# A change to a kernel

A Trainium2 kernel in raw Bass. Each change is traced through the code before it is run; then its result is given, and at the end why.

## The inputs

From the reference program:

~~~python
D_MODEL = 1024
BATCH = 1
SEQ = 128
DEPTH = 2
DEC_BATCH = 1
DEC_SEQ = 128
PAST_LEN = 128
GRID_W = 64
N_EVEN = (DEPTH + 1) // 2
N_ODD = DEPTH // 2
POOL_WINDOWS = (2, 4, 8, 16)
POOL_GROUPS = 4
POOL_GROUP_DIM = D_MODEL // 8
POOL_DIM = POOL_GROUPS * POOL_GROUP_DIM
HEAD_DIM = 64
N_Q_HEADS = (D_MODEL // 2) // HEAD_DIM
N_KV_HEADS = 2
Q_PER_KV = N_Q_HEADS // N_KV_HEADS
Q_DIM = N_Q_HEADS * HEAD_DIM
KV_DIM = N_KV_HEADS * HEAD_DIM
ATTN_WINDOW = 128
ATTN_BLOCK = 128
ATTN_SCALE = HEAD_DIM ** -0.5
ROPE_BASE = 10000.0
ROPE_AXIS_DIM = HEAD_DIM // 2
IN_AB = POOL_DIM + Q_DIM + 2 * KV_DIM
MIX_AB = POOL_DIM + Q_DIM
CONV_DIM = D_MODEL
CONV_WIDTH = 31
N_GROUPS = 4
EXPERTS_PER_GROUP = 4
N_EXPERTS = N_GROUPS * EXPERTS_PER_GROUP
TOP_K_IN_GROUP = 2
EXPERT_HIDDEN = D_MODEL // 2
EPS = 1e-6
NEG_BIG = -1e30
kernel_name = "hybrid_pool_swa_conformer_hmoe_dit_step"
~~~

The reference program's inputs, by name, type and shape:

~~~text
x_prompt: float32 [1, 128, 1024]
x_sample: float32 [1, 128, 1024]
cache_k: float32 [1, 1, 128, 2, 64]
cache_v: float32 [1, 1, 128, 2, 64]
c: float32 [1, 1024]
c_ctx: float32 [1024]
w_ada: float32 [2, 1024, 6144]
b_ada: float32 [2, 6144]
norm_mix_g: float32 [2, 1024]
norm_ffn_g: float32 [2, 1024]
w_in_ab: float32 [1, 1024, 1280]
pool_w: float32 [1, 4, 128, 128]
pool_scale: float32 [1, 512]
attn_sink: float32 [1, 8]
w_out_ab: float32 [1, 1024, 1024]
conv_w1: float32 [1, 1024, 2048]
conv_b1: float32 [1, 2048]
conv_dw: float32 [1, 31, 1024]
conv_dw_b: float32 [1, 1024]
conv_ln_g: float32 [1, 1024]
conv_ln_b: float32 [1, 1024]
conv_w2: float32 [1, 1024, 1024]
conv_b2: float32 [1, 1024]
router_grp: float32 [2, 1024, 4]
router_exp: float32 [2, 4, 1024, 4]
moe_w1: float32 [2, 16, 1024, 512]
moe_w3: float32 [2, 16, 1024, 512]
moe_w2: float32 [2, 16, 512, 1024]
final_g: float32 [1024]
~~~

## The kernel

This version passes the check below. Parts that the changes do not touch are left out, as marked.

~~~python
from contextlib import ExitStack
import numpy as np
import concourse.bass as bass
from concourse import mybir
P = 128
ALU = mybir.AluOpType
ACT = mybir.ActivationFunctionType
F32 = mybir.dt.float32
AX = mybir.AxisListType
D = 1024
DC = D // P
TG = 128
NT = 2 * TG
HD = 64
NH = 8
NE = 16
FF = 512
FC = FF // P
EPS = 1e-6
SCALE = HD ** -0.5
TAPS = 31
HALF = TAPS // 2
UL = TG + 2 * HALF
WINDOWS = (2, 4, 8, 16)
APAD = 8
AL = TG + 2 * APAD
PE_CHUNKS = (0, 7)
DVE_CHUNKS = ((1, 2, 3), (4, 5, 6))
UNROLL = 3
DIAGS = 16
BLOCK = 8
SLOTS = 6
PAIRS = NE // 2
CAP = 64
LIMITS = (CAP + 0.5, 2 * CAP + 0.5)
TW = 512
C_ID, C_ROT, C_COS, C_SIN, C_CNT, C_SEL, C_IOTA, C_UPPER = 0, 128, 256, 384, 512, 1024, 1026, 1154
C_W = 1282
V_NMIX, V_NFFN, V_FIN, V_CB1, V_DWB, V_LNG, V_LNB, V_CB2, V_PSC, V_CCTX, V_C = (
    0, 16, 32, 40, 56, 64, 72, 80, 88, 92, 100)
V_ROWS = 108
def ada_keys(l, *parts):
    return [("ada", l, 2 * p + h) for p in parts for h in range(2)]
ADA_NORM_0 = ada_keys(0, 0, 1)
ADA_PROJ_0 = ada_keys(0, 2, 3)
ADA_SOFTMAX_0 = ada_keys(0, 4)
ADA_ROUTE = (ada_keys(0, 5) + ada_keys(1, 0, 1), ada_keys(1, 5))
ADA_CONV = ada_keys(1, 2, 3, 4)
def weight_stream():
    moe = lambda l: [(k, l, 2 * i + u) for i in range(PAIRS) for k in ("w1", "w3", "w2") for u in range(2)]
    return (ADA_NORM_0 + [("in", 0, n) for n in range(3)] + ADA_PROJ_0 + ADA_SOFTMAX_0
            + [("out", 0, n) for n in range(2)] + ADA_ROUTE[0] + moe(0)
            + [("cw1", 1, n) for n in (0, 2, 1, 3)] + ADA_CONV
            + [("cw2", 1, n) for n in range(2)] + ADA_ROUTE[1] + moe(1))
STREAM = weight_stream()
ADA = {key: n for n, key in enumerate(k for k in STREAM if k[0] == "ada")}
TILE = {key: n for n, key in enumerate(STREAM)}
def backbone(nc, x_prompt, x_sample, cache_k, cache_v, c, c_ctx, w_ada, b_ada, norm_mix_g, norm_ffn_g,
# ... lines 59 to 61 left out
    with ExitStack() as ctx:
        def sb(name, shape, dt=F32):
            return ctx.enter_context(nc.sbuf_tensor(name, shape, dt))
        def sem(name):
            return ctx.enter_context(nc.semaphore(name))
        ps = ctx.enter_context(nc.psum_tensor("ps", [P, 8, 512], F32))
# ... lines 68 to 70 left out
        ps_norm = ps[:, 5, 0:NT]
# ... lines 72 to 75 left out
        ones = sb("ones", [P, P])
# ... lines 77 to 81 left out
        sq = sb("sq", [P, DC, NT])
        vec = sb("vec", [P, V_ROWS])
        bias = sb("bias", [P, 2, 48])
# ... lines 85 to 91 left out
        gain = sb("gain", [P, 2, 2, DC, 2])
# ... lines 93 to 123 left out
        upad = work[:, 0:DC * 2 * UL].rearrange("p (c g t) -> p c g t", c=DC, g=2)
# ... lines 125 to 172 left out
        mod_done = sem("mod_done")
# ... lines 174 to 177 left out
        mod_taken = sem("mod_taken")
        x_ready = [sem(f"x_ready{n}") for n in range(5)]
        sq_ready = [sem(f"sq_ready{n}") for n in range(5)]
        ss_done = [sem(f"ss_done{n}") for n in range(5)]
# ... lines 182 to 201 left out
        pooled_ready = sem("pooled_ready")
        pool_done = sem("pool_done")
        mix_ready = sem("mix_ready")
        glu_done = sem("glu_done")
        sig_ready = sem("sig_ready")
        u_ready = sem("u_ready")
        tap_done = sem("tap_done")
        conv_ready = sem("conv_ready")
        mean_done = sem("mean_done")
        mean_ready = sem("mean_ready")
        cent_ready = sem("cent_ready")
        csq_ready = sem("csq_ready")
        var_done = sem("var_done")
# ... lines 215 to 253 left out
        def wtile(key):
            w = ring[:, TILE[key] % SLOTS, :]
            return w.rearrange("p (k n) -> p k n", k=FC if key[0] == "w2" else DC)
        def landed(eng, key):
            n = TILE[key]
            eng.wait_ge(slot_full[n % SLOTS], 16 * (n // SLOTS + 1))
        def used(eng, key):
            eng.wait_ge(tiles_used, TILE[key] + 1)
        def product(eng, done, kind, l, k):
            if k % 4 < 2:
                eng.wait_ge(done, k // 4 + 1)
            else:
                used(eng, (kind, l, k // 4))
        SOURCE = {
# ... lines 268 to 273 left out
        LAST_IN = ("in", 0, 2)
        block = ctx.enter_context(nc.Block())
        @block.sync
        def _(sp):
            def load(key):
                n = TILE[key]
                src = SOURCE[key[0]](key[1], key[2])
                width = src.shape[1]
                dst = ring[:, n % SLOTS, 0:DC * width].rearrange("p (k n) -> p k n", k=DC)
                if n >= SLOTS:
                    sp.wait_ge(tiles_used, n - SLOTS + 1)
                sp.dma_start(dst, src.rearrange("(k p) n -> p k n", p=P)).then_inc(slot_full[n % SLOTS], 16)
            for g, x in enumerate((x_prompt, x_sample)):
                sp.dma_start(xtok[:, g, :], x[0]).then_inc(s_x, 16)
            sp.wait_ge(small_issued, 2)
            for key in STREAM[:TILE["w1", 0, 0]]:
                load(key)
            def load_experts(l):
                first = TILE["w1", l, 0]
                with sp.Fori(0, PAIRS) as i:
                    for j, w in enumerate((moe_w1, moe_w3, moe_w2)):
                        for u in range(2):
                            n = first + 2 * j + u
                            k = FC if j == 2 else DC
                            dst = ring[:, n % SLOTS, :].rearrange("p (k n) -> p k n", k=k)
                            src = w[l, bass.ds(i * 2 + u, 1)].rearrange("o (k p) n -> p (o k) n", p=P)
                            sp.wait_ge(tiles_used, i * 6 + (n - SLOTS + 1))
                            sp.dma_start(dst, src).then_inc(slot_full[n % SLOTS], 16)
            load_experts(0)
            for key in STREAM[TILE["w2", 0, NE - 1] + 1:TILE["w1", 1, 0]]:
                load(key)
            load_experts(1)
            for g, y in enumerate((y_prompt, y_sample)):
                sp.wait_ge(out_ready[g], 2)
                sp.dma_start(y[0], xtok[:, g, :]).then_inc(s_out, 16)
            sp.wait_ge(s_out, 64)
        @block.tensor
        def _(pe):
            def mm(out, lhsT, rhs, start=True, stop=True):
                return nc.tensor.matmul(out, lhsT, rhs, start=start, stop=stop, skip_group_check=True)
            def ada_rows(key):
                landed(pe, key)
                w = wtile(key)
                if ADA[key]:
                    pe.wait_ge(part_ready, ADA[key])
                for k in range(DC):
                    q = 32 * (k % 4)
                    last = mm(ps_part[q:q + 32, :], csil[:, k, :], w[:, k, :], k < 4, k >= 4)
                last.then_inc(tiles_used, 1)
            def ada_turn(key):
                n = ADA[key]
                pe.wait_ge(part_ready, n + 1)
                for m in range(4):
                    last = mm(ps_ada[:, 4 * key[2] + m, :], part[:, n % 2, m * P:(m + 1) * P], sel)
                last.then_inc(mod_done, 1)
            def ada(keys):
                for j, key in enumerate(keys):
                    ada_rows(key)
                    if j:
                        ada_turn(keys[j - 1])
                ada_turn(keys[-1])
            def column_sums(dst, src, ready, count, done):
                for k in range(DC):
                    pe.wait_ge(ready, count(k))
                    last = mm(dst, ones[:, :], src[:, k, :], k == 0, k == DC - 1)
                last.then_inc(done, 1)
            def norm_sums(n):
                column_sums(ps_norm, sq, sq_ready[n], lambda k: k + 1, ss_done[n])
            pe.wait_ge(s_cst, 16)
            pe.wait_ge(s_x, 32)
            for k in range(DC):
                for g in range(2):
                    last = nc.tensor.transpose(psx[:, k, g * TG:(g + 1) * TG], xtok[:, g, k * P:(k + 1) * P],
                                               ident)
# ... lines 348 to 359 left out
            pe.wait_ge(s_fill, 2)
            mm(ps[:, 4, 256:256 + NH], ones[0:1, :],
               sinkrow[0:1, :].rearrange("o (i r) -> o r i", r=2)).then_inc(s_vt, 1)
            pe.wait_ge(s_csil, 1)
            pe.wait_ge(s_prep, 1)
            norm_sums(0)
            ada(ADA_NORM_0)
            def project(key, out, ready=None):
                landed(pe, key)
                w = wtile(key)
                for m in range(4):
                    for k in range(DC):
                        if ready is not None and m == 0:
                            pe.wait_ge(ready, k + 1)
                        last = mm(out(m), w[:, k, m * P:(m + 1) * P], hT[:, k, :], k == 0, k == DC - 1)
                last.then_inc(tiles_used, 1)
            project(("in", 0, 0), lambda m: psx[:, m, :], h_ready[0])
            project(("in", 0, 1), lambda m: psx[:, 4 + m, :])
            landed(pe, LAST_IN)
            w = ring[:, TILE[LAST_IN] % SLOTS, 0:DC * 2 * P].rearrange("p (k n) -> p k n", k=DC)
# ... lines 380 to 395 left out
            for r in range(2):
                lo, hi = 64 * r, 64 * r + 64
                for i in range(4):
                    kv = (2 * i + r) // 4
                    mm(ps[:, r, i * P:(i + 1) * P], qT[lo:hi, i, 0:TG], kT[lo:hi, int(kv != r), 0:TG])
            nc_last = None
            for r in range(2):
                lo, hi = 64 * r, 64 * r + 64
                for i in range(4):
                    kv = (2 * i + r) // 4
                    at = (i % 2) * 2 * P
                    b = 2 + 2 * r + i // 2
                    mm(ps[:, b, at:at + P], qT[lo:hi, i, TG:NT], kT[lo:hi, int(kv != r), TG:NT])
                    nc_last = mm(ps[:, b, at + P:at + 2 * P], qT[lo:hi, i, TG:NT], ckT[lo:hi, int(kv != r), :])
            nc_last.then_inc(scores_done, 1)
            pe.wait_ge(mod_taken, 2)
            ada(ADA_SOFTMAX_0)
            for n in range(24):
                if n % 8 == 0:
                    pe.wait_ge(probs_ready, n // 8 + 1)
                last = nc.tensor.transpose(ps[:, n // 4, (n % 4) * P:(n % 4 + 1) * P], probs[:, n, :], ident)
                if n % 4 == 3:
# ... lines 418 to 433 left out
            for n in range(2):
# ... lines 435 to 437 left out
                for m in range(4):
                    for k in range(DC):
                        last = mm(psx[:, 4 * n + m, :], w[:, k, m * P:(m + 1) * P], mixT[:, k, :],
                                  k == 0, k == DC - 1)
                    if m == 1:
                        last.then_inc(y_done[0], 1)
                last.then_inc(tiles_used, 1)
            norm_sums(1)
            def moe(l, n):
                for k in range(DC):
                    pe.wait_ge(h_ready[n], k + 1)
                    for g in range(2):
                        last = mm(ps_logit[:, g, 0:20], hT[:, k, g * TG:(g + 1) * TG],
                                  wr[:, l, k, :], k == 0, k == DC - 1)
                last.then_inc(route_done, 1)
                for g in range(2):
                    for k in range(DC):
                        last = nc.tensor.transpose(ps[:, 2 * g + k // 4, (k % 4) * P:(k % 4 + 1) * P],
                                                   hT[:, k, g * TG:(g + 1) * TG], ident)
                        if k % 4 == 3:
                            last.then_inc(htok_done, 1)
                pe.wait_ge(mod_taken, (3, 6)[l])
                ada(ADA_ROUTE[l])
                pe.wait_ge(mask_ready, l + 1)
                mm(ps_rank[:, 0, :], upper, mask[:, 0, :])
                mm(ps_rank[:, 1, :], upper, mask[:, 1, :], True, False)
                mm(ps_rank[:, 1, :], ones[:, :], mask[:, 0, :], False, True)
                mm(ps_rank[:, 2, :], ones[:, :], mask[:, 0, :], True, False)
                mm(ps_rank[:, 2, :], ones[:, :], mask[:, 1, :], False, True).then_inc(rank_done, 1)
                pe.wait_ge(htok_ready, 4 * l + 4)
                for b in range(4):
                    mm(ps[:, b, :], zrow[0:1, 0:P], zrow[0:1, :])
                pe.wait_ge(gate_ready, l + 1)
                first = TILE["w1", l, 0]
                tiles = [first + j for j in range(6)]
                w1, w3, w2 = ([ring[:, tiles[2 * j + u] % SLOTS, :].rearrange("p (k n) -> p k n", k=k)
                               for u in range(2)] for j, k in ((0, DC), (1, DC), (2, FC)))
                with pe.Fori(0, PAIRS) as i:
                    n = i + l * PAIRS
                    def tile_landed(j):
                        pe.wait_ge(slot_full[tiles[j] % SLOTS], i * 16 + 16 * (tiles[j] // SLOTS + 1))
                    way = pe.value_load(path[0:1, bass.ds(i, 1)], min_val=0, max_val=2)
                    def compact(r, last_round):
                        pe.wait_ge(pick_ready[r], n + (l + 1 if r == 0 else 1))
                        for g in range(2):
                            last = nc.tensor.transpose(ps[:, 7, g * TG:(g + 1) * TG], pick_gate[:, g, :], ident)
# ... lines 484 to 546 left out
                    with pe.Else():
# ... lines 548 to 552 left out
                        with pe.Else():
                            pe.wait_ge(gdiag_ready, n + 1)
                            mm(ps[:, 4, :], ones[:, :], gate_diag).then_inc(gatebc_done, 1)
                            pe.wait_ge(gatebc_ready, n + 1)
                            for u in range(2):
# ... lines 558 to 584 left out
            for h in range(2):
                for half, j in ((0, 0), (1, 2)):
# ... lines 587 to 589 left out
                    for m in range(4):
                        b = (4 * h + m) % 6
                        if half == 0 and 4 * h + m >= 6:
                            pe.wait_ge(u_ready, 4 * h + m - 5)
                        for k in range(DC):
                            if h == 0 and half == 0 and m == 0:
                                pe.wait_ge(h_ready[2], k + 1)
                            last = mm(ps[:, b, half * NT:(half + 1) * NT], w[:, k, m * P:(m + 1) * P],
                                      hT[:, k, :], k == 0, k == DC - 1)
                        if half and m < 3:
                            last.then_inc(glu_done, 1)
                    last.then_inc(tiles_used, 1)
            pe.wait_ge(mod_taken, 5)
            for n in range(len(PE_CHUNKS) * (TAPS + 1)):
                j, t = divmod(n, TAPS + 1)
                k = PE_CHUNKS[j]
                if t == 0:
                    pe.wait_ge(u_ready, max(k + 1, 4))
                pe.wait_ge(diag_ready, n + 1)
                rows = upad[:, k, :, t:t + TG] if t < TAPS else ones[:, 0:1].unsqueeze(2).to_broadcast([P, 2, TG])
                last = mm(ps[:, 2 + j, 0:NT], diag[:, n % DIAGS, :], rows, t == 0, t == TAPS)
                last.then_inc(diag_used if t < TAPS else dconv_done, 1)
                b = n // BLOCK
                if n % BLOCK == BLOCK - 1 and b <= len(ADA_CONV):
# ... lines 614 to 617 left out
            pe.wait_ge(conv_ready, 1)
            pe.wait_ge(dconv_ready, len(PE_CHUNKS))
            column_sums(ps[:, 5, 0:NT], conv, conv_ready, lambda k: 1, mean_done)
            column_sums(ps[:, 4, 0:NT], sq, csq_ready, lambda k: k + 1, var_done)
            for n in range(2):
# ... lines 623 to 627 left out
                        if n == 0 and m == 0:
                            pe.wait_ge(cs_ready, k + 1)
                        last = mm(psx[:, 4 * n + m, :], w[:, k, m * P:(m + 1) * P], hT[:, k, :],
                                  k == 0, k == DC - 1)
                    if m == 1:
                        last.then_inc(y_done[2], 1)
                last.then_inc(tiles_used, 1)
            norm_sums(3)
            moe(1, 3)
            norm_sums(4)
            pe.wait_ge(hpre_ready[4], DC)
            for g in range(2):
                for k in range(DC):
                    last = nc.tensor.transpose(ps[:, 2 * g + k // 4, (k % 4) * P:(k % 4 + 1) * P],
# ... lines 642 to 644 left out
        def _(act):
            def vrow(at, src):
                n = src.shape[0] // P
                act.dma_start(rows_v[at:at + n, :], src.rearrange("(r p) -> r p", p=P)).then_inc(s_rows, 16)
# ... lines 649 to 661 left out
            act.dma_start(sinkrow[:, :], attn_sink).then_inc(s_rows, 16)
            act.sem_inc(small_issued, 1)
            act.wait_ge(s_vec, 1)
            act.wait_ge(s_fill, 1)
            nc.scalar.activation(csil[:, :, 0:2].rearrange("p k g -> p g k"), vec[:, V_CCTX:V_CCTX + 2 * DC].rearrange("p (g k) -> p g k", g=2),
                                 ACT.Silu).then_inc(s_csil, 1)
            def norm_act(n, shift, meanwhile=None):
                for k in range(DC):
                    act.wait_ge(x_ready[n], k + 1)
                    nc.scalar.activation(sq[:, k, :], xT[:, k, :], ACT.Square).then_inc(sq_ready[n], 1)
                act.wait_ge(ss_done[n], 1)
                nc.scalar.activation(root[:, :], ps_norm, ACT.Sqrt, bias=eps[:, 0:1],
                                     scale=1.0 / D).then_inc(root_ready[n], 1)
                if meanwhile is not None:
                    meanwhile()
                if shift is None:
                    return
                for k in range(DC):
                    act.wait_ge(hpre_ready[n], k + 1)
                    for g in range(2):
                        last = nc.scalar.activation(hT[:, k, g * TG:(g + 1) * TG], hT[:, k, g * TG:(g + 1) * TG],
                                                    ACT.Identity, bias=mod[:, shift[0], shift[1] + k, g:g + 1])
                    last.then_inc(h_ready[n], 1)
            def take_part(keys):
                for key in keys:
                    n = ADA[key]
                    used(act, key)
                    if n >= 2:
                        act.wait_ge(mod_done, n - 1)
                    nc.scalar.activation(part[:, n % 2, :], ps_part, ACT.Copy).then_inc(part_ready, 1)
            act.wait_ge(s_fill, 2)
# ... lines 693 to 715 left out
            nc.scalar.activation(esink[:, :, :], esink[:, :, :], ACT.Exp).then_inc(exp_ready, 1)
            take_part(ADA_SOFTMAX_0)
            for b in (1, 3, 5):
                act.wait_ge(pt_done, b + 1)
                nc.scalar.activation(probsT[:, 4 * b:4 * b + 4, :], ps[:, b, :], ACT.Copy).then_inc(pt_ready, 1)
            act.wait_ge(pv_done, 1)
            nc.scalar.activation(mixT[:, 4:8, :], psx[:, 0:4, :], ACT.Copy).then_inc(mix_ready, 1)
            norm_act(1, (0, 24))
            def moe_act(l):
                for b in range(4):
                    act.wait_ge(htok_done, 4 * l + b + 1)
                    nc.scalar.activation(htok[:, b // 2, (b % 2) * 512:(b % 2 + 1) * 512], ps[:, b, :],
                                         ACT.Copy).then_inc(htok_ready, 1)
                take_part(ADA_ROUTE[l])
                act.wait_ge(gexp_in, l + 1)
                nc.scalar.activation(rs[:, 2:4, :], rs[:, 0:2, :], ACT.Exp).then_inc(gexp_out, 1)
                nc.scalar.activation(rg[:, 1], rg[:, 0], ACT.Exp).then_inc(gexp_out, 1)
                act.wait_ge(gate_ready, l + 1)
                first = TILE["w1", l, 0]
                with act.Fori(0, PAIRS) as i:
                    n = i + l * PAIRS
                    way = act.value_load(path[0:1, bass.ds(i, 1)], min_val=0, max_val=2)
                    def compact(r, last_round):
                        act.wait_ge(gather_done[r], n * 2 + 1)
                        nc.scalar.activation(hsel[:, 0:4, :], ps[:, 4, :].rearrange("p (k j) -> p k j", k=4),
                                             ACT.Copy).then_inc(hsel_lo[r], 1)
                        act.wait_ge(hid_done[r], n * 2 + 1)
                        nc.scalar.activation(sil, ps[:, 6, :], ACT.Silu).then_inc(sil_ready[r], 1)
                        act.wait_ge(turn_done[r], n * 2 + 1)
                        nc.scalar.activation(hidT[:, 0:2, :], ps[:, 6, 0:2 * P].rearrange("p (f j) -> p f j", f=2),
                                             ACT.Copy).then_inc(hidT_lo[r], 1)
                        act.wait_ge(ysel_done[r], n * 2 + 1)
                        nc.scalar.activation(ysel[:, 0:512], ps[:, 4, :], ACT.Copy).then_inc(ysel_lo[r], 1)
                    with act.If(way == 0):
                        compact(0, True)
                        act.sem_inc(hsel_lo[1], 1)
                        act.sem_inc(sil_ready[1], 1)
                        act.sem_inc(hidT_lo[1], 1)
                        act.sem_inc(ysel_lo[1], 1)
                        act.sem_inc(dense_sil_ready, 2 * FC)
                    with act.Else():
                        with act.If(way == 1):
                            compact(0, False)
                            compact(1, True)
                            act.sem_inc(dense_sil_ready, 2 * FC)
                        with act.Else():
                            for u in range(2):
                                for m in range(FC):
                                    act.wait_ge(dense_done, n * 2 * FC + (FC * u + m + 1))
                                    if u:
                                        act.wait_ge(dense_act_ready, n * 2 * FC + (m + 1))
                                    nc.scalar.activation(dense_sil[:, m, :], ps[:, 4 + m, 0:NT],
                                                         ACT.Silu).then_inc(dense_sil_ready, 1)
                            for r in range(2):
                                act.sem_inc(hsel_lo[r], 1)
                                act.sem_inc(sil_ready[r], 1)
                                act.sem_inc(hidT_lo[r], 1)
                                act.sem_inc(ysel_lo[r], 1)
            moe_act(0)
            norm_act(2, (1, 0))
            def sigmoids(a, b):
                for m in range(a, b):
                    if m % 4 == 3:
                        used(act, ("cw1", 1, 2 + m // 4))
                    else:
                        act.wait_ge(glu_done, 3 * (m // 4) + m % 4 + 1)
                    nc.scalar.activation(sq[:, m, :], ps[:, m % 6, NT:2 * NT], ACT.Sigmoid,
                                         bias=vec[:, V_CB1 + DC + m:V_CB1 + DC + m + 1]).then_inc(sig_ready, 1)
            def diagonals(b):
                for n in range(b * BLOCK, (b + 1) * BLOCK):
                    j, t = divmod(n, TAPS + 1)
                    k = PE_CHUNKS[j]
                    if n >= DIAGS:
                        before = n - DIAGS
                        if before % (TAPS + 1) == TAPS:
                            act.wait_ge(dconv_done, before // (TAPS + 1) + 1)
                        else:
                            act.wait_ge(diag_used, before - before // (TAPS + 1) + 1)
                    tap = dw[:, k, t:t + 1] if t < TAPS else vec[:, V_DWB + k:V_DWB + k + 1]
                    nc.scalar.activation(diag[:, n % DIAGS, :], ident, ACT.Copy, scale=tap).then_inc(diag_ready, 1)
            blocks = len(PE_CHUNKS) * (TAPS + 1) // BLOCK
            sigmoids(0, 4)
            diagonals(0)
# ... lines 799 to 810 left out
            for k in range(DC):
                act.wait_ge(cent_ready, k + 1)
                nc.scalar.activation(sq[:, k, :], conv[:, k, :], ACT.Square).then_inc(csq_ready, 1)
            act.wait_ge(var_done, 1)
            nc.scalar.activation(root[:, :], ps[:, 4, 0:NT], ACT.Sqrt, bias=eps[:, 0:1],
                                 scale=1.0 / D).then_inc(croot_ready, 1)
            for k in range(DC):
                act.wait_ge(cn_ready, k + 1)
                nc.scalar.activation(hT[:, k, :], conv[:, k, :], ACT.Silu, bias=vec[:, V_LNB + k:V_LNB + k + 1],
                                     scale=vec[:, V_LNG + k:V_LNG + k + 1]).then_inc(cs_ready, 1)
            for k in range(DC):
                product(act, y_done[2], "cw2", 1, k)
                nc.scalar.activation(sq[:, k, :], psx[:, k, :], ACT.Identity,
                                     bias=vec[:, V_CB2 + k:V_CB2 + k + 1]).then_inc(yb_ready, 1)
            norm_act(3, (1, 24))
            moe_act(1)
            norm_act(4, None)
            for g in range(2):
                act.wait_ge(out_t, g + 1)
                nc.scalar.activation(xtok[:, g, 0:512], ps[:, 2 * g, :], ACT.Copy).then_inc(out_ready[g], 1)
        @block.gpsimd
        def _(pool):
            def vrow(at, src):
                n = src.shape[0] // P
                pool.dma_start(rows_v[at:at + n, :], src.rearrange("(r p) -> r p", p=P)).then_inc(s_rows_conv, 16)
            vrow(V_CB1, conv_b1[0])
            vrow(V_DWB, conv_dw_b[0])
            vrow(V_LNG, conv_ln_g[0])
            vrow(V_LNB, conv_ln_b[0])
            vrow(V_CB2, conv_b2[0])
            vrow(V_PSC, pool_scale[0])
            pool.dma_start(rows_dw[:, :], conv_dw[0]).then_inc(s_rows_conv, 16)
            pool.dma_start(cktok[:, :], cache_k[0, 0].rearrange("t h d -> t (h d)")).then_inc(s_kv, 16)
            pool.dma_start(cvtok[:, :], cache_v[0, 0].rearrange("t h d -> t (h d)")).then_inc(s_kv, 16)
            pool.dma_start(poolw[:, :, :], pool_w[0].rearrange("g c d -> c g d")).then_inc(s_kv, 16)
            pool.sem_inc(small_issued, 1)
            nc.gpsimd.memset(csil[:, :, :], 0.0).then_inc(s_fill, 1)
            nc.gpsimd.memset(ones[:, :], 1.0)
            nc.gpsimd.memset(eps[:, :], EPS)
            nc.gpsimd.memset(gate[:, :, :], 0.0)
            nc.gpsimd.memset(slot[:, :, :], -1.0)
            nc.gpsimd.memset(zrow[:, :], 0.0).then_inc(s_fill, 1)
            nc.gpsimd.memset(apad[:, :, :, :], 0.0).then_inc(s_fill, 1)
            pool.wait_ge(a_ready, 1)
            src, at = apad, 0
            for n in range(4):
                step = 1 << n
                length = AL - 2 * step + 1
                dst = asum[:, n % 2]
                nc.gpsimd.tensor_tensor(dst[:, n:4, :, 0:length], src[:, n:4, :, 0:length],
                                        src[:, n:4, :, step:step + length], ALU.add).then_inc(s_pool, 1)
                pool.wait_ge(s_pool, 3 * n + 1)
                lo = APAD - WINDOWS[n] // 2
                nc.gpsimd.tensor_tensor(mean4[:, :, :], dst[:, n, :, lo:lo + TG],
                                        icnt[:, n:n + 1, :].to_broadcast([P, 2, TG]), ALU.mult).then_inc(s_pool, 1)
                pool.wait_ge(s_pool, 3 * n + 2)
                last = nc.gpsimd.tensor_tensor(apad[:, n, :, APAD:APAD + TG], mean4[:, :, :],
                                               apad[:, n, :, APAD:APAD + TG], ALU.subtract).then_inc(s_pool, 1)
                pool.wait_ge(s_pool, 3 * n + 3)
                src = dst
            pool.sem_inc(pooled_ready, 1)
        @block.vector
        def _(dve):
            chain = [0]
            V = nc.vector
            def link(ins):
                chain[0] += 1
                ins.then_inc(s_dve, 1)
                dve.wait_ge(s_dve, chain[0])
            def take_mod(l, p0, p1):
                dve.wait_ge(mod_done, ADA["ada", l, 2 * p1 - 1] + 1)
                a, b = 8 * p0, 8 * p1
                link(V.tensor_tensor(mod[:, l, a:b, :], ps_ada[:, a:b, :],
                                     bias[:, l, a:b].unsqueeze(2).to_broadcast([P, b - a, 2]), ALU.add))
                for which, p, v in ((0, 1, V_NMIX), (1, 4, V_NFFN)):
                    if p0 <= p < p1:
                        g = vec[:, v + DC * l:v + DC * (l + 1)].unsqueeze(2).to_broadcast([P, DC, 2])
                        link(V.scalar_tensor_tensor(out=gain[:, l, which], in0=mod[:, l, 8 * p:8 * p + 8, :],
                                                    scalar=1.0, in1=g, op0=ALU.add, op1=ALU.mult))
                dve.sem_inc(mod_taken, 1)
            def norm_dve(n, g_of):
                dve.wait_ge(root_ready[n], 1)
                link(V.reciprocal(rstd[:, :], root[:, :]))
                for k in range(DC):
                    for g in range(2):
                        t = slice(g * TG, (g + 1) * TG)
                        last = V.scalar_tensor_tensor(out=hT[:, k, t], in0=xT[:, k, t], scalar=g_of(k, g),
                                                      in1=rstd[:, t], op0=ALU.mult, op1=ALU.mult)
                    last.then_inc(hpre_ready[n], 1)
            def residual(n, y, l, part, ready):
                for k in range(DC):
                    ready(k)
                    for g in range(2):
                        t = slice(g * TG, (g + 1) * TG)
                        last = V.scalar_tensor_tensor(out=xT[:, k, t], in0=y[:, k, t],
                                                      scalar=mod[:, l, 8 * part + k, g:g + 1],
                                                      in1=xT[:, k, t], op0=ALU.mult, op1=ALU.add)
                    last.then_inc(x_ready[n], 1)
# ... lines 909 to 911 left out
            dve.wait_ge(s_vt, 1)
            V.tensor_copy(vec[:, :], ps[:, 4, 0:V_ROWS]).then_inc(s_vec, 1)
            V.tensor_copy(bias[:, :, :], ps[:, 4, 128:224].rearrange("p (l m) -> p l m", l=2))
            V.tensor_copy(dw[:, :, :], ps[:, 5, 0:DC * TAPS].rearrange("p (c t) -> p c t", c=DC))
            V.tensor_copy(sink[:, :], ps[:, 4, 256:256 + NH])
            pr = ps[:, 6, 0:320].rearrange("p (e r) -> p e r", e=4)
            for l in range(2):
                for g in range(4):
                    V.tensor_copy(wr[:, l, :, 4 * g:4 * g + 4],
                                  pr[:, :, 32 * l + 8 * g:32 * l + 8 * g + 8].rearrange("p e c -> p c e"))
                last = V.tensor_copy(wr[:, l, :, 16:20], pr[:, :, 64 + 8 * l:72 + 8 * l].rearrange("p e c -> p c e"))
            last.then_inc(s_prep, 1)
            dve.wait_ge(s_prep, 1)
            take_mod(0, 0, 2)
            norm_dve(0, lambda k, g: gain[:, 0, 0, k, g:g + 1])
            dve.wait_ge(qkv_done, 1)
            V.tensor_copy(qT, psx[:, 4:8, :]).then_inc(qraw_ready, 1)
            V.tensor_copy(kT[:, 0, :], ps[:, 4, 0:NT])
            V.tensor_copy(vlat[:, :], ps[:, 4, NT:NT + P])
            V.tensor_copy(ckT[:, 0, :], ps[:, 4, NT + P:NT + 2 * P]).then_inc(qraw_ready, 1)
            dve.wait_ge(qraw_ready, 2)
# ... lines 933 to 950 left out
            link(V.scalar_tensor_tensor(out=nmax[:, :, :], in0=smax[:, :, :], scalar=SCALE,
                                        in1=sink[:, :].unsqueeze(1).to_broadcast([P, 2, NH]),
                                        op0=ALU.mult, op1=ALU.max))
            V.tensor_scalar(nmax[:, :, :], nmax[:, :, :], -1.0, None, ALU.mult).then_inc(nmax_ready, 1)
            dve.wait_ge(nmax_ready, 1)
            V.tensor_tensor(esink[:, :, :], nmax[:, :, :], sink[:, :].unsqueeze(1).to_broadcast([P, 2, NH]),
# ... lines 957 to 980 left out
            def first_match(out, eq, a, b):
                link(V.tensor_copy(a, eq))
                link(V.tensor_tensor(a[:, :, 1:4], eq[:, :, 1:4], eq[:, :, 0:3], ALU.add))
                link(V.tensor_copy(b, a))
                link(V.tensor_tensor(b[:, :, 2:4], a[:, :, 2:4], a[:, :, 0:2], ALU.add))
                link(V.scalar_tensor_tensor(out=out, in0=b, scalar=1.0, in1=eq, op0=ALU.is_equal, op1=ALU.mult))
            def wide(v, n=4):
                return v.unsqueeze(2).to_broadcast([P, 2, n])
            def route(l):
# ... lines 990 to 1020 left out
                link(V.tensor_tensor(rs[:, 10], rs[:, 3], t0, ALU.mult))
                link(V.tensor_tensor(rg[:, 7], rg[:, 7], wide(rs[:, 9]), ALU.mult))
                link(V.tensor_tensor(rg[:, 9], rg[:, 9], wide(rs[:, 10]), ALU.mult))
                link(V.tensor_tensor(rg[:, 10], rg[:, 7], rg[:, 9], ALU.add))
                link(V.tensor_tensor(gate[:, :, 0:NE].rearrange("p g (a e) -> p g a e", a=4), sel,
                                     rg[:, 10].unsqueeze(2).to_broadcast([P, 2, 4, 4]), ALU.mult))
                dve.wait_ge(mod_done, ADA[ADA_ROUTE[l][-1]] + 1)
                if l == 0:
                    take_mod(0, 5, 6)
                    take_mod(1, 0, 2)
                else:
                    take_mod(1, 5, 6)
                dve.wait_ge(rank_done, l + 1)
                link(V.scalar_tensor_tensor(out=slot[:, :, 0:NE], in0=ps_rank[:, 0:2, :], scalar=1.0,
                                            in1=mask[:, :, :], op0=ALU.add, op1=ALU.mult))
                V.tensor_scalar(slot[:, :, 0:NE], slot[:, :, 0:NE], -1.0, None, ALU.add)
                link(V.tensor_reduce(crowd[:, :], ps_rank[:, 2, :].rearrange("p (i u) -> p i u", u=2), AX.X, ALU.max))
                link(V.tensor_scalar(over[:, :], crowd[:, :], LIMITS[1], None, ALU.is_gt))
                V.scalar_tensor_tensor(out=path[:, :], in0=crowd[:, :], scalar=LIMITS[0], in1=over[:, :],
                                       op0=ALU.is_gt, op1=ALU.add).then_inc(gate_ready, 1)
                dve.wait_ge(gate_ready, l + 1)
            def choose(l, i, later, r):
                shape = [P, 2, 2, CAP]
                e = slice(0, 2) if i is None else bass.ds(i * 2 + 2 * later, 2)
                V.tensor_tensor(pick.rearrange("p g (u j) -> p g u j", u=2),
                                iota[:, r * CAP:(r + 1) * CAP].unsqueeze(1).unsqueeze(1).to_broadcast(shape),
                                slot[:, :, e].unsqueeze(3).to_broadcast(shape), ALU.is_equal).then_inc(picked[r], 1)
                base = l * (PAIRS + 1) + later if r == 0 else l * PAIRS
                dve.wait_ge(picked[r], base + 1 if i is None else i + (base + 1))
                V.tensor_tensor(pick_gate.rearrange("p g (u j) -> p g u j", u=2),
                                pick.rearrange("p g (u j) -> p g u j", u=2),
                                gate[:, :, e].unsqueeze(3).to_broadcast(shape), ALU.mult).then_inc(pick_ready[r], 1)
            def experts(l):
                first = TILE["w1", l, 0]
                choose(l, None, 0, 0)
                with dve.Fori(0, PAIRS) as i:
                    n = i + l * PAIRS
                    way = dve.value_load(path[0:1, bass.ds(i, 1)], min_val=0, max_val=2)
                    def compact(r, last_round):
                        dve.wait_ge(spread_done[r], n + 1)
                        V.tensor_copy(spread, ps[:, 7, 0:NT]).then_inc(spread_ready[r], 1)
                        dve.wait_ge(gather_done[r], n * 2 + 2)
# ... lines 1063 to 1135 left out
            def glu(m):
                dve.wait_ge(sig_ready, m + 1)
                V.scalar_tensor_tensor(out=upad[:, m, :, HALF:HALF + TG],
                                       in0=ps[:, m % 6, 0:NT].rearrange("p (g t) -> p g t", g=2),
                                       scalar=vec[:, V_CB1 + m:V_CB1 + m + 1],
                                       in1=sq[:, m, :].rearrange("p (g t) -> p g t", g=2),
                                       op0=ALU.add, op1=ALU.mult).then_inc(u_ready, 1)
            def convolve(r):
                chunks = DVE_CHUNKS[r]
                base, n = TAPS * len(chunks) * r, len(chunks)
                dve.wait_ge(u_ready, chunks[-1] + 1)
                for k in chunks:
                    V.tensor_scalar(cv[k], upad[:, k, :, 0:TG], dw[:, k, 0:1], vec[:, V_DWB + k:V_DWB + k + 1],
                                    ALU.mult, ALU.add).then_inc(tap_done, 1)
                with dve.Fori(0, (TAPS - 1) // UNROLL) as i:
                    for s in range(UNROLL):
                        tap = i * UNROLL + (s + 1)
                        for j, k in enumerate(chunks):
                            dve.wait_ge(tap_done, i * (UNROLL * n) + (base + s * n + j + 1))
                            V.scalar_tensor_tensor(out=cv[k], in0=upad[:, k, :, bass.ds(tap, TG)],
                                                   scalar=dw[:, k, bass.ds(tap, 1)], in1=cv[k],
                                                   op0=ALU.mult, op1=ALU.add).then_inc(tap_done, 1)
                dve.wait_ge(tap_done, base + TAPS * n)
            for m in range(4):
                glu(m)
            convolve(0)
            for m in range(4, DC):
                glu(m)
            convolve(1)
            dve.sem_inc(conv_ready, 1)
            take_mod(1, 2, 5)
            dve.wait_ge(mean_ready, 1)
            for k in range(DC):
                V.tensor_tensor(conv[:, k, :], conv[:, k, :], mean[:, :], ALU.subtract).then_inc(cent_ready, 1)
            dve.wait_ge(croot_ready, 1)
            link(V.reciprocal(rstd[:, :], root[:, :]))
            for k in range(DC):
                V.tensor_tensor(conv[:, k, :], conv[:, k, :], rstd[:, :], ALU.mult).then_inc(cn_ready, 1)
            residual(3, sq, 1, 2, lambda k: dve.wait_ge(yb_ready, k + 1))
            norm_dve(3, lambda k, g: gain[:, 1, 1, k, g:g + 1])
            route(1)
            experts(1)
# ... lines 1178 to 1208 left out
INPUTS = ("x_prompt", "x_sample", "cache_k", "cache_v", "c", "c_ctx", "w_ada", "b_ada", "norm_mix_g",
# ... lines 1210 to 1212 left out
OUTPUTS = (("y_prompt", (1, TG, D)), ("y_sample", (1, TG, D)), ("state_k", (1, 1, TG, 2, HD)),
           ("state_v", (1, 1, TG, 2, HD)))
def kernel(**inputs):
# ... lines 1216 to 1219 left out
    for name in INPUTS:
        a = np.ascontiguousarray(inputs[name])
        arrays[f"in_{name}"] = a
        args.append(nc.dram_tensor(f"in_{name}", a.shape, mybir.dt.from_np(a.dtype), kind="ExternalInput").ap())
    arrays["in_shape_consts"] = shape_constants()
    args.append(nc.dram_tensor("in_shape_consts", (P, C_W), F32, kind="ExternalInput").ap())
    for name, shape in OUTPUTS:
        args.append(nc.dram_tensor(f"out_{name}", shape, F32, kind="ExternalOutput").ap())
# ... lines 1228 to 1231 left out
~~~

## The check

Each version is built for the chip and then run in the instruction-level simulator with its race detector on. The run must end, and the outputs must be finite and agree with the reference within bounds. A version can fail by a data race, a semaphore race, a deadlock, NaN or inf, wrong values, a read of memory that it has not written, or a refusal by the build. The simulator fills memory that was never written with NaN and refuses most reads of bytes that still belong to an earlier tile.

## Change 1, to the kernel above

~~~diff
--- before.py
+++ after.py
@@ -24,8 +24,8 @@
 WINDOWS = (2, 4, 8, 16)
 APAD = 8
 AL = TG + 2 * APAD
-PE_CHUNKS = (0, 7)
-DVE_CHUNKS = ((1, 2, 3), (4, 5, 6))
+PE_CHUNKS = (6, 7)
+DVE_CHUNKS = ((0, 1), (2, 3), (4, 5))
 UNROLL = 3
 DIAGS = 16
 BLOCK = 8
@@ -41,7 +41,7 @@
 V_ROWS = 108
 def ada_keys(l, *parts):
     return [("ada", l, 2 * p + h) for p in parts for h in range(2)]
-ADA_NORM_0 = ada_keys(0, 0, 1)
+ADA_NORM_0 = ada_keys(0, 1, 0)
 ADA_PROJ_0 = ada_keys(0, 2, 3)
 ADA_SOFTMAX_0 = ada_keys(0, 4)
 ADA_ROUTE = (ada_keys(0, 5) + ada_keys(1, 0, 1), ada_keys(1, 5))
@@ -205,6 +205,8 @@
         glu_done = sem("glu_done")
         sig_ready = sem("sig_ready")
         u_ready = sem("u_ready")
+        value_ready = sem("value_ready")
+        gated_u_ready = sem("gated_u_ready")
         tap_done = sem("tap_done")
         conv_ready = sem("conv_ready")
         mean_done = sem("mean_done")
@@ -337,8 +339,14 @@
                     pe.wait_ge(ready, count(k))
                     last = mm(dst, ones[:, :], src[:, k, :], k == 0, k == DC - 1)
                 last.then_inc(done, 1)
-            def norm_sums(n):
-                column_sums(ps_norm, sq, sq_ready[n], lambda k: k + 1, ss_done[n])
+            def norm_sum(n, k):
+                pe.wait_ge(sq_ready[n], k + 1)
+                last = mm(ps_norm, ones[:, :], sq[:, k, :], k == 0, k == DC - 1)
+                if k == DC - 1:
+                    last.then_inc(ss_done[n], 1)
+            def norm_sums(n, start=0):
+                for k in range(start, DC):
+                    norm_sum(n, k)
             pe.wait_ge(s_cst, 16)
             pe.wait_ge(s_x, 32)
             for k in range(DC):
@@ -363,7 +371,9 @@
             pe.wait_ge(s_csil, 1)
             pe.wait_ge(s_prep, 1)
             norm_sums(0)
-            ada(ADA_NORM_0)
+            ada(ADA_NORM_0[:2])
+            pe.wait_ge(mod_taken, 1)
+            ada(ADA_NORM_0[2:])
             def project(key, out, ready=None):
                 landed(pe, key)
                 w = wtile(key)
@@ -408,7 +418,7 @@
                     mm(ps[:, b, at:at + P], qT[lo:hi, i, TG:NT], kT[lo:hi, int(kv != r), TG:NT])
                     nc_last = mm(ps[:, b, at + P:at + 2 * P], qT[lo:hi, i, TG:NT], ckT[lo:hi, int(kv != r), :])
             nc_last.then_inc(scores_done, 1)
-            pe.wait_ge(mod_taken, 2)
+            pe.wait_ge(mod_taken, 3)
             ada(ADA_SOFTMAX_0)
             for n in range(24):
                 if n % 8 == 0:
@@ -441,8 +451,11 @@
                                   k == 0, k == DC - 1)
                     if m == 1:
                         last.then_inc(y_done[0], 1)
+                    if 4 * n + m == DC - 2:
+                        for k in range(DC // 2):
+                            norm_sum(1, k)
                 last.then_inc(tiles_used, 1)
-            norm_sums(1)
+            norm_sums(1, DC // 2)
             def moe(l, n):
                 for k in range(DC):
                     pe.wait_ge(h_ready[n], k + 1)
@@ -456,18 +469,19 @@
                                                    hT[:, k, g * TG:(g + 1) * TG], ident)
                         if k % 4 == 3:
                             last.then_inc(htok_done, 1)
-                pe.wait_ge(mod_taken, (3, 6)[l])
-                ada(ADA_ROUTE[l])
                 pe.wait_ge(mask_ready, l + 1)
                 mm(ps_rank[:, 0, :], upper, mask[:, 0, :])
                 mm(ps_rank[:, 1, :], upper, mask[:, 1, :], True, False)
                 mm(ps_rank[:, 1, :], ones[:, :], mask[:, 0, :], False, True)
                 mm(ps_rank[:, 2, :], ones[:, :], mask[:, 0, :], True, False)
                 mm(ps_rank[:, 2, :], ones[:, :], mask[:, 1, :], False, True).then_inc(rank_done, 1)
+                pe.wait_ge(mod_taken, (4, 7)[l])
+                ada(ADA_ROUTE[l])
                 pe.wait_ge(htok_ready, 4 * l + 4)
                 for b in range(4):
                     mm(ps[:, b, :], zrow[0:1, 0:P], zrow[0:1, :])
                 pe.wait_ge(gate_ready, l + 1)
+                pe.wait_ge(mod_taken, (6, 8)[l])
                 first = TILE["w1", l, 0]
                 tiles = [first + j for j in range(6)]
                 w1, w3, w2 = ([ring[:, tiles[2 * j + u] % SLOTS, :].rearrange("p (k n) -> p k n", k=k)
@@ -599,12 +613,13 @@
                         if half and m < 3:
                             last.then_inc(glu_done, 1)
                     last.then_inc(tiles_used, 1)
-            pe.wait_ge(mod_taken, 5)
+            pe.wait_ge(mod_taken, 6)
             for n in range(len(PE_CHUNKS) * (TAPS + 1)):
                 j, t = divmod(n, TAPS + 1)
                 k = PE_CHUNKS[j]
                 if t == 0:
-                    pe.wait_ge(u_ready, max(k + 1, 4))
+                    pe.wait_ge(gated_u_ready, j + 1)
+                    pe.wait_ge(u_ready, 4)
                 pe.wait_ge(diag_ready, n + 1)
                 rows = upad[:, k, :, t:t + TG] if t < TAPS else ones[:, 0:1].unsqueeze(2).to_broadcast([P, 2, TG])
                 last = mm(ps[:, 2 + j, 0:NT], diag[:, n % DIAGS, :], rows, t == 0, t == TAPS)
@@ -631,8 +646,11 @@
                                   k == 0, k == DC - 1)
                     if m == 1:
                         last.then_inc(y_done[2], 1)
+                    if 4 * n + m == DC - 2:
+                        for k in range(DC // 2):
+                            norm_sum(3, k)
                 last.then_inc(tiles_used, 1)
-            norm_sums(3)
+            norm_sums(3, DC // 2)
             moe(1, 3)
             norm_sums(4)
             pe.wait_ge(hpre_ready[4], DC)
@@ -665,10 +683,12 @@
             act.wait_ge(s_fill, 1)
             nc.scalar.activation(csil[:, :, 0:2].rearrange("p k g -> p g k"), vec[:, V_CCTX:V_CCTX + 2 * DC].rearrange("p (g k) -> p g k", g=2),
                                  ACT.Silu).then_inc(s_csil, 1)
-            def norm_act(n, shift, meanwhile=None):
-                for k in range(DC):
+            def squares(n, start, stop):
+                for k in range(start, stop):
                     act.wait_ge(x_ready[n], k + 1)
                     nc.scalar.activation(sq[:, k, :], xT[:, k, :], ACT.Square).then_inc(sq_ready[n], 1)
+            def norm_act(n, shift, meanwhile=None, start=0):
+                squares(n, start, DC)
                 act.wait_ge(ss_done[n], 1)
                 nc.scalar.activation(root[:, :], ps_norm, ACT.Sqrt, bias=eps[:, 0:1],
                                      scale=1.0 / D).then_inc(root_ready[n], 1)
@@ -676,6 +696,8 @@
                     meanwhile()
                 if shift is None:
                     return
+                if n == 0:
+                    act.wait_ge(mod_taken, 2)
                 for k in range(DC):
                     act.wait_ge(hpre_ready[n], k + 1)
                     for g in range(2):
@@ -726,10 +748,10 @@
                     act.wait_ge(htok_done, 4 * l + b + 1)
                     nc.scalar.activation(htok[:, b // 2, (b % 2) * 512:(b % 2 + 1) * 512], ps[:, b, :],
                                          ACT.Copy).then_inc(htok_ready, 1)
-                take_part(ADA_ROUTE[l])
                 act.wait_ge(gexp_in, l + 1)
                 nc.scalar.activation(rs[:, 2:4, :], rs[:, 0:2, :], ACT.Exp).then_inc(gexp_out, 1)
                 nc.scalar.activation(rg[:, 1], rg[:, 0], ACT.Exp).then_inc(gexp_out, 1)
+                take_part(ADA_ROUTE[l])
                 act.wait_ge(gate_ready, l + 1)
                 first = TILE["w1", l, 0]
                 with act.Fori(0, PAIRS) as i:
@@ -781,6 +803,11 @@
                         act.wait_ge(glu_done, 3 * (m // 4) + m % 4 + 1)
                     nc.scalar.activation(sq[:, m, :], ps[:, m % 6, NT:2 * NT], ACT.Sigmoid,
                                          bias=vec[:, V_CB1 + DC + m:V_CB1 + DC + m + 1]).then_inc(sig_ready, 1)
+                    if m in PE_CHUNKS:
+                        act.wait_ge(u_ready, 1)
+                        nc.scalar.activation(upad[:, m, :, HALF:HALF + TG],
+                                             ps[:, m % 6, 0:NT].rearrange("p (g t) -> p g t", g=2), ACT.Identity,
+                                             bias=vec[:, V_CB1 + m:V_CB1 + m + 1]).then_inc(value_ready, 1)
             def diagonals(b):
                 for n in range(b * BLOCK, (b + 1) * BLOCK):
                     j, t = divmod(n, TAPS + 1)
@@ -819,10 +846,12 @@
                 nc.scalar.activation(hT[:, k, :], conv[:, k, :], ACT.Silu, bias=vec[:, V_LNB + k:V_LNB + k + 1],
                                      scale=vec[:, V_LNG + k:V_LNG + k + 1]).then_inc(cs_ready, 1)
             for k in range(DC):
+                if k == DC // 2 + 1:
+                    squares(3, 0, DC // 2)
                 product(act, y_done[2], "cw2", 1, k)
                 nc.scalar.activation(sq[:, k, :], psx[:, k, :], ACT.Identity,
                                      bias=vec[:, V_CB2 + k:V_CB2 + k + 1]).then_inc(yb_ready, 1)
-            norm_act(3, (1, 24))
+            norm_act(3, (1, 24), start=DC // 2)
             moe_act(1)
             norm_act(4, None)
             for g in range(2):
@@ -869,6 +898,11 @@
                 pool.wait_ge(s_pool, 3 * n + 3)
                 src = dst
             pool.sem_inc(pooled_ready, 1)
+            for j, k in enumerate(PE_CHUNKS):
+                pool.wait_ge(value_ready, j + 1)
+                rows = upad[:, k, :, HALF:HALF + TG]
+                nc.gpsimd.tensor_tensor(rows, rows, sq[:, k, :].rearrange("p (g t) -> p g t", g=2),
+                                        ALU.mult).then_inc(gated_u_ready, 1)
         @block.vector
         def _(dve):
             chain = [0]
@@ -888,9 +922,13 @@
                         link(V.scalar_tensor_tensor(out=gain[:, l, which], in0=mod[:, l, 8 * p:8 * p + 8, :],
                                                     scalar=1.0, in1=g, op0=ALU.add, op1=ALU.mult))
                 dve.sem_inc(mod_taken, 1)
-            def norm_dve(n, g_of):
+            def norm_root(n):
                 dve.wait_ge(root_ready[n], 1)
                 link(V.reciprocal(rstd[:, :], root[:, :]))
+            def norm_dve(n, g_of):
+                norm_root(n)
+                norm_rows(n, g_of)
+            def norm_rows(n, g_of):
                 for k in range(DC):
                     for g in range(2):
                         t = slice(g * TG, (g + 1) * TG)
@@ -922,8 +960,10 @@
                 last = V.tensor_copy(wr[:, l, :, 16:20], pr[:, :, 64 + 8 * l:72 + 8 * l].rearrange("p e c -> p c e"))
             last.then_inc(s_prep, 1)
             dve.wait_ge(s_prep, 1)
-            take_mod(0, 0, 2)
-            norm_dve(0, lambda k, g: gain[:, 0, 0, k, g:g + 1])
+            norm_root(0)
+            take_mod(0, 1, 2)
+            norm_rows(0, lambda k, g: gain[:, 0, 0, k, g:g + 1])
+            take_mod(0, 0, 1)
             dve.wait_ge(qkv_done, 1)
             V.tensor_copy(qT, psx[:, 4:8, :]).then_inc(qraw_ready, 1)
             V.tensor_copy(kT[:, 0, :], ps[:, 4, 0:NT])
@@ -1024,12 +1064,6 @@
                 link(V.tensor_tensor(rg[:, 10], rg[:, 7], rg[:, 9], ALU.add))
                 link(V.tensor_tensor(gate[:, :, 0:NE].rearrange("p g (a e) -> p g a e", a=4), sel,
                                      rg[:, 10].unsqueeze(2).to_broadcast([P, 2, 4, 4]), ALU.mult))
-                dve.wait_ge(mod_done, ADA[ADA_ROUTE[l][-1]] + 1)
-                if l == 0:
-                    take_mod(0, 5, 6)
-                    take_mod(1, 0, 2)
-                else:
-                    take_mod(1, 5, 6)
                 dve.wait_ge(rank_done, l + 1)
                 link(V.scalar_tensor_tensor(out=slot[:, :, 0:NE], in0=ps_rank[:, 0:2, :], scalar=1.0,
                                             in1=mask[:, :, :], op0=ALU.add, op1=ALU.mult))
@@ -1053,6 +1087,12 @@
             def experts(l):
                 first = TILE["w1", l, 0]
                 choose(l, None, 0, 0)
+                dve.wait_ge(mod_done, ADA[ADA_ROUTE[l][-1]] + 1)
+                if l == 0:
+                    take_mod(0, 5, 6)
+                    take_mod(1, 0, 2)
+                else:
+                    take_mod(1, 5, 6)
                 with dve.Fori(0, PAIRS) as i:
                     n = i + l * PAIRS
                     way = dve.value_load(path[0:1, bass.ds(i, 1)], min_val=0, max_val=2)
@@ -1159,9 +1199,10 @@
             for m in range(4):
                 glu(m)
             convolve(0)
-            for m in range(4, DC):
+            convolve(1)
+            for m in range(4, PE_CHUNKS[0]):
                 glu(m)
-            convolve(1)
+            convolve(2)
             dve.sem_inc(conv_ready, 1)
             take_mod(1, 2, 5)
             dve.wait_ge(mean_ready, 1)
~~~

### Trace

1. Hunks in order.
 - `PE_CHUNKS` becomes (6, 7) and `DVE_CHUNKS` three pairs.
 - `ADA_NORM_0` becomes parts 1, 0, which alters `STREAM`, `ADA` and ring slots.
 - Two new semaphores, `value_ready` and `gated_u_ready`.
 - PE: `norm_sums` is split into `norm_sum`; the first ada run is split around `mod_taken` 1; `mod_taken` thresholds move; half of norm sums 1 and 3 move into the output projections (`ps_norm`, bank 5); rank products move ahead of `ada(ADA_ROUTE[l])`; conv waits change.
 - ACT: `squares`, a `mod_taken` 2 wait for norm 0, `take_part` after the exps, value rows of chunks 6 and 7 into `upad`, squares inside the cw2 drain.
 - Pool: two in-place products on `upad`.
 - DVE: `norm_root`/`norm_rows` split, two `take_mod` calls at the start, route's `take_mod` moved into `experts`, new convolve order.

2. Ada indices. `ada_keys(0, 1, 0)` gives halves 2, 3, 0, 1, so `ADA` maps them to 0, 1, 2, 3. `take_mod(0, 1, 2)` waits `mod_done` ADA[half 3]+1 = 2. `take_mod(0, 0, 1)` waits ADA[half 1]+1 = 4. `ada_turn` writes columns by `key[2]`, so each half lands in its own columns. Gain is formed from part 1 only, inside the first take. The counts agree.

3. Does the first ada split deadlock? PE after `norm_sums(0)` runs two keys, reaching `mod_done` 2, then waits `mod_taken` 1. DVE gets there after `root_ready[0]` and `mod_done` 2. ACT's call is left out, but its place can be bounded: PE puts `norm_sums(0)` before ada, so `take_part` cannot precede the squares; the old DVE took mod before `hpre_ready`, so it cannot follow the shift loop. It is therefore the `meanwhile` call, after `root_ready`. ACT takes parts 0 and 1, DVE releases `mod_taken` 1, PE runs keys 2 and 3, ACT takes them. DVE issues its rows, then takes part 0 and makes `mod_taken` 2. ACT waits for 2 before using shift columns `mod[:, 0, 0+k]`. The cycle does not exist, and the new ACT wait supplies the ordering that `hpre_ready` used to carry.

4. Could PE's left-out ada run of `ADA_PROJ_0` overwrite `ps_ada` during the second take? PE first executes `project(..., h_ready[0])`; `h_ready` follows ACT's `mod_taken` 2. Ordered, even if an unseen wait still says 1.

5. Thresholds of `mod_taken`. Takes in order: part 1 (1), part 0 (2), parts 2-3 (3), part 4 (4), then 5 and 6 in `experts(0)`, 7 after the convolution, 8 in `experts(1)`. PE waits 3 before softmax ada, 4 and 7 before route ada, 6 and 8 before the expert loop, 6 before conv. The middle takes are in unprinted lines, but the old constants 2, 3, 5, 6 fit one added take each.

6. Moved rank products. PE now does `mask_ready`, ranks, `rank_done`, then ada, while DVE reads `ps_rank`. Can ada's banks collide with that read? `ps_part` takes 512 columns, a whole bank; `ps_ada` is 48 by 2. During the old conv, ada ran while cw1 data and tap sums were live in banks 0-5, so those two sit in banks 6 and 7. The old order let PE write `ps_rank` while DVE read `ps_ada`, which puts these two in different banks. That `ps_rank` does not overlay `ps_part` rests on a left-out line; nothing printed suggests an overlay, and that point stays open. PE to the expert loop: the new `mod_taken` (6, 8) wait is what replaces the old ordering through `gate_ready`.

7. Does the reorder block? ACT: htok copies, then `gexp_in`, exps, then `take_part`. DVE route needs `gexp_out` and `rank_done`, neither of which now needs ada. It signals `gate_ready`, chooses, then waits `mod_done`. Besides its landed weight tiles, PE's ada needs ACT only, and ACT has passed the exps. `mod_done` arrives, both takes run, PE passes 6 (or 8). No cycle.

8. Norm sums inside the out projection. At n=1, m=2 PE issues `norm_sum(1, 0..3)`. These need `sq_ready[1]` 4, hence `x_ready[1]` 4, hence residual rows 0..3. `product` for k=0,1 needs `y_done` 1; k=2,3 need tile 0 used; both come from n=0. No wait on m=3. The group opens bank 5 with start at k=0; m=3 then writes `psx` row 7, whose start clears bits of its own bank, and psx row 6 is already finished. The Trainium skill's PSUM page confines that clearing to the bank of the output, so the bank 5 partial sum survives. `last` in `norm_sum` is local, and the tile increment still sits on m=3's final product.

9. The same for cw2. ACT at k=5 first runs `squares(3, 0, 4)`. Rows 0..3 of `yb_ready` are done, so DVE raises `x_ready[3]` to 4. ACT's k=4 needs `y_done[2]` 2, raised at n=1, m=1, before PE stops at m=2. `squares` overwrites `sq[k]` only after the residual reads it, via `x_ready`. `start=4` finishes k=4..7, and `ss_done` comes at k=7.

10. Convolution counts. `base` is 62r for pairs: 0, 62, 124. Trip i=0, s=0 waits base+1, base+2; i=5, s=1 waits base+30+2+1; the last, i=9, s=2, j=1, waits base+54+4+2 = base+60, the increment of the previous tap on that chunk. The end waits base+62. `convolve(1)` needs `u_ready` 4, made by glu 0..3; `convolve(2)` needs 6, made by glu 4, 5. `u_ready` now ends at 6, and printed waiters ask at most 6. Table `cv` is left out; entry 0 cannot be confirmed.

11. New `upad` access. For m=6 ACT waits `glu_done` 6, reads bank 0 after PE's own `u_ready` 1 wait freed it, writes `sq[6]`, then waits `u_ready` 1 and writes `upad[:, 6, :, 15:143]` as value plus `V_CB1` bias. Pool's program is printed and zeroes no pads, so that initialisation precedes glu 0 in the left-out DVE lines; `u_ready` 1 then orders it. Pool waits `value_ready` 1 and reads `upad` and `sq`; the ScalarE queue is strict FIFO, so the earlier sigmoid write precedes. Both operands are SBUF, legal for Pool. For m=7 the waits are tile cw1 3 used on ACT, then `value_ready` 2 on Pool.

12. PE conv: `gated_u_ready` j+1 covers the rows; `u_ready` 4 covers the pads and banks 2, 3, last read by glu 2 and 3. Banks 0 and 1, read by ACT for m=6, 7, are rewritten by cw2 only after those waits. Squares rewrite `sq[6]` after mean, dconv and hence Pool.

13. Could ACT stall on `diag_used` before sigmoids 6 and 7? Printed order is `sigmoids(0, 4)`, `diagonals(0)`, then left-out lines. Sixteen diagonals need no wait; with block 2 ahead of `sigmoids(4, 8)` PE's first tap would wait on ACT for ever. The order is unseen and is the largest remaining doubt; nothing printed establishes it.

14. Weighing: no printed line yields a failure. The riskiest access is ACT and Pool writing `upad`, closed by `act.wait_ge(u_ready, 1)` and `pe.wait_ge(gated_u_ready, j + 1)`. The forecast is a pass, with a deadlock in the unseen ACT order as the leading alternative.

Verdict before the run: it passes the check (chance of passing: 80 in 100).

### Result

The version passed the check.

## Why change 1 passed

A near version deadlocked:

~~~text
DeadlockException: Deadlock detected!
simulate(): machine quiescent with 64 timeline(s) still parked — deadlock:
  core 0 I-1926: parked on SemWait { wait: SyncWait { sync_type: semaphore, id: 135, ant_name: Some("sq_ready3"), wait_mode: sem_ge_imm, wait_value: Some(1), wait_reg: None }, receive_overhead_ns: 29 }
  core 0 I-202: parked on SemWait { wait: SyncWait { sync_type: semaphore, id: 106, ant_name: Some("tiles_used"), wait_mode: sem_ge_reg, wait_value: None, wait_reg: Some("SP_tmp_199") }, receive_overhead_ns: 0 }
[cut]
~~~

From that version to this one (the hunks that bear on the fault; 5 others are left out):

~~~diff
--- before.py
+++ after.py
@@ -681,8 +684,10 @@
             nc.scalar.activation(csil[:, :, 0:2].rearrange("p k g -> p g k"), vec[:, V_CCTX:V_CCTX + 2 * DC].rearrange("p (g k) -> p g k", g=2),
                                  ACT.Silu).then_inc(s_csil, 1)
-            def norm_act(n, shift, meanwhile=None):
-                for k in range(DC):
+            def squares(n, start, stop):
+                for k in range(start, stop):
                     act.wait_ge(x_ready[n], k + 1)
                     nc.scalar.activation(sq[:, k, :], xT[:, k, :], ACT.Square).then_inc(sq_ready[n], 1)
+            def norm_act(n, shift, meanwhile=None, start=0):
+                squares(n, start, DC)
                 act.wait_ge(ss_done[n], 1)
                 nc.scalar.activation(root[:, :], ps_norm, ACT.Sqrt, bias=eps[:, 0:1],
@@ -837,8 +847,10 @@
                                      scale=vec[:, V_LNG + k:V_LNG + k + 1]).then_inc(cs_ready, 1)
             for k in range(DC):
+                if k == DC // 2 + 1:
+                    squares(3, 0, DC // 2)
                 product(act, y_done[2], "cw2", 1, k)
                 nc.scalar.activation(sq[:, k, :], psx[:, k, :], ACT.Identity,
                                      bias=vec[:, V_CB2 + k:V_CB2 + k + 1]).then_inc(yb_ready, 1)
-            norm_act(3, (1, 24))
+            norm_act(3, (1, 24), start=DC // 2)
             moe_act(1)
             norm_act(4, None)
~~~

The easiest place to break is the second output projection. After the products of `m` = 2 at `n` = 1, PE runs `norm_sum(3, 0)` to `norm_sum(3, 3)`, before `m` = 3 and before the last cw2 tile raises `tiles_used`. ACT drains the same projection, and its rows 6 and 7 wait in `product` for that tile to be used. The squares must therefore come before row 6.

The version that passed does this: at `k == DC // 2 + 1`, which is 5, ACT runs `squares(3, 0, DC // 2)`. Rows 0 to 4 are drained by then. They need at most `y_done[2]` 2, raised at `m` = 1, and the first cw2 tile, so DVE can raise `x_ready[3]` to 4 and PE goes on.

In the near version `norm_act` did all squares after the whole drain. ACT stopped at row 6 for a tile that PE had not finished, and PE stopped for the first square. The message shows a park on `sq_ready3` with value 1, likely PE's `norm_sum(3, 0)`. The `tiles_used` park in a register wait is likely SP's expert loader, stalled behind it.

The deciding rule comes from the code: PE's wait sits ahead of the increment that ACT needs.

On a chip. No chip run of this version is shown, and a pass in the simulator leaves that open.

The trace in hindsight. The forecast was right. Step 9 decided it: it places the squares at `k` = 5, with `y_done[2]` 2 raised before PE stops. It did not say that row 6 waits for the unfinished tile, which is what forbids a later place, and step 14 named `upad` as the riskiest access instead. 

Steps 3, 5, 8, 11 and 13 rested partly on left-out lines: the `meanwhile` call, the middle takes, the drain of the first projection, the pad initialisation and the ACT order of diagonals and sigmoids. The pass settles for the simulator the open doubts over the `ps_rank` overlay, entry 0 of `cv`, and a stall on `diag_used`.

To carry over. When part of a reduction is moved into the middle of a producer's loop, check that the engine supplying its inputs reaches them before its first wait on something that producer signals only after the moved part.
